# Re-staging of the differential-attention head pipeline into grouped steps, with a merged mask matmul and a new issue order in the forgetting-attention groups

A Trainium2 kernel in Tile, reviewed for correctness before it was run.

## The reference

~~~python
import math
import jax, jax.numpy as jnp
from jax import lax
import numpy as np
D_MODEL = 1024
BATCH = 1
SEQ = 256
DEPTH = 2
N_A_LAYERS = DEPTH // 2
N_B_LAYERS = DEPTH - N_A_LAYERS
HEAD_DIM = 64
A_HEADS = D_MODEL // (2 * HEAD_DIM)
A_VDIM = 2 * HEAD_DIM
A_QK_WIDTH = A_HEADS * 2 * HEAD_DIM
A_V_WIDTH = A_HEADS * A_VDIM
B_HEADS = D_MODEL // HEAD_DIM
B_WIDTH = B_HEADS * HEAD_DIM
FFN_HIDDEN = 256 * ((8 * D_MODEL // 3 + 255) // 256)
BLOCK_Q = 128
NUM_BUCKETS = 32
MAX_DISTANCE = 128
N_MOD = 9
EPS = 1e-6
kernel_name = "yoco_diffattn_fox_macaron_adaln"
def rms_norm(x, g):
    xf = x.astype(jnp.float32)
    y = xf * lax.rsqrt(jnp.mean(xf * xf, axis=-1, keepdims=True) + EPS)
    return (y * g.astype(jnp.float32)).astype(x.dtype)
def modulate(h, shift, scale):
    return h * (1 + scale[:, None, :]) + shift[:, None, :]
def swiglu(h, w_in, w_out):
    g, u = jnp.split(h @ w_in, 2, axis=-1)
    return (jax.nn.silu(g) * u) @ w_out
def t5_bucket(rel):
    n = jnp.maximum(rel, 0)
    max_exact = NUM_BUCKETS // 2
    nf = jnp.maximum(n, 1).astype(jnp.float32)
    large = max_exact + (jnp.log(nf / max_exact) / math.log(MAX_DISTANCE / max_exact)
                         * (NUM_BUCKETS - max_exact)).astype(jnp.int32)
    large = jnp.minimum(large, NUM_BUCKETS - 1)
    return jnp.where(n < max_exact, n, large)
def to_blocks(t):
    b, s = t.shape[:2]
    t = t.reshape((b, s // BLOCK_Q, BLOCK_Q) + t.shape[2:])
    return jnp.moveaxis(t, 1, 0)
def from_blocks(t):
    t = jnp.moveaxis(t, 0, 1)
    return t.reshape((t.shape[0], t.shape[1] * t.shape[2]) + t.shape[3:])
def lambda_init_fn(layer):
    return 0.8 - 0.6 * math.exp(-0.3 * layer)
def diff_attention(h, w_qkv, w_o, lam_params, subln_g, rel_bias, lambda_init):
    b, s, _ = h.shape
    qkv = h @ w_qkv
    q, k, v = jnp.split(qkv, [A_QK_WIDTH, 2 * A_QK_WIDTH], axis=-1)
    q = q.reshape(b, s, A_HEADS, 2, HEAD_DIM)
    k = k.reshape(b, s, A_HEADS, 2, HEAD_DIM)
    v = v.reshape(b, s, A_HEADS, A_VDIM)
    lf = lam_params.astype(jnp.float32)
    lam = jnp.exp(jnp.sum(lf[0] * lf[1])) - jnp.exp(jnp.sum(lf[2] * lf[3])) + lambda_init
    table = rel_bias.astype(jnp.float32)
    k_pos = jnp.arange(s)
    scale = HEAD_DIM ** -0.5
    def block(args):
        qb, blk = args
        q_pos = blk * BLOCK_Q + jnp.arange(BLOCK_Q)
        rel = q_pos[:, None] - k_pos[None, :]
        bias = jnp.take(table, t5_bucket(rel), axis=0)
        bias = jnp.transpose(bias, (2, 0, 1))[None, :, None]
        logits = jnp.einsum('bqhmd,bkhmd->bhmqk', qb, k).astype(jnp.float32) * scale + bias
        logits = jnp.where(rel >= 0, logits, -jnp.inf)
        p = jax.nn.softmax(logits, axis=-1)
        w = p[:, :, 0] - lam * p[:, :, 1]
        return jnp.einsum('bhqk,bkhe->bqhe', w.astype(v.dtype), v)
    nb = s // BLOCK_Q
    o = from_blocks(lax.map(block, (to_blocks(q), jnp.arange(nb))))
    o = rms_norm(o, subln_g) * (1 - lambda_init)
    return o.reshape(b, s, A_V_WIDTH) @ w_o
def shared_kv(x, c_act, kv_ada_w, kv_ada_b, kv_norm_g, kv_w, fgate_w, fgate_b):
    b, s, _ = x.shape
    shift, scale = jnp.split(c_act @ kv_ada_w + kv_ada_b, 2, axis=-1)
    h = modulate(rms_norm(x, kv_norm_g), shift, scale)
    k, v = jnp.split(h @ kv_w, 2, axis=-1)
    k = k.reshape(b, s, B_HEADS, HEAD_DIM)
    v = v.reshape(b, s, B_HEADS, HEAD_DIM)
    log_f = jax.nn.log_sigmoid((h @ fgate_w + fgate_b).astype(jnp.float32))
    F = jnp.cumsum(log_f, axis=1)
    return k, v, F
def forgetting_attention(h, w_q, w_o, k, v, F):
    b, s, _ = h.shape
    q = (h @ w_q).reshape(b, s, B_HEADS, HEAD_DIM)
    k_pos = jnp.arange(s)
    F_k = jnp.transpose(F, (0, 2, 1))
    scale = HEAD_DIM ** -0.5
    def block(args):
        qb, Fqb, blk = args
        q_pos = blk * BLOCK_Q + jnp.arange(BLOCK_Q)
        causal = q_pos[:, None] >= k_pos[None, :]
        decay = jnp.transpose(Fqb, (0, 2, 1))[..., None] - F_k[:, :, None, :]
        logits = jnp.einsum('bqhd,bkhd->bhqk', qb, k).astype(jnp.float32) * scale + decay
        logits = jnp.where(causal, logits, -jnp.inf)
        p = jax.nn.softmax(logits, axis=-1)
        return jnp.einsum('bhqk,bkhd->bqhd', p.astype(v.dtype), v)
    nb = s // BLOCK_Q
    o = from_blocks(lax.map(block, (to_blocks(q), to_blocks(F), jnp.arange(nb))))
    return o.reshape(b, s, B_WIDTH) @ w_o
def setup_inputs(seed: int = 0) -> dict:
    key = jax.random.key(seed)
    ks = jax.random.split(key, 21)
    f32 = jnp.float32
    D = D_MODEL
    def nrm(k, shape, std):
        return jax.random.normal(k, shape, f32) * std
    return {
        "x": nrm(ks[0], (BATCH, SEQ, D), 1.0),
        "c": nrm(ks[1], (BATCH, D), 1.0),
        "ada_w": nrm(ks[2], (DEPTH, D, N_MOD * D), 0.5 * D ** -0.5),
        "ada_b": nrm(ks[3], (DEPTH, N_MOD * D), 0.02),
        "norm_g": 1.0 + nrm(ks[4], (DEPTH, 3, D), 0.02),
        "ffn_w_in": nrm(ks[5], (DEPTH, 2, D, 2 * FFN_HIDDEN), D ** -0.5),
        "ffn_w_out": nrm(ks[6], (DEPTH, 2, FFN_HIDDEN, D), FFN_HIDDEN ** -0.5),
        "a_w_qkv": nrm(ks[7], (N_A_LAYERS, D, 2 * A_QK_WIDTH + A_V_WIDTH), D ** -0.5),
        "a_w_o": nrm(ks[8], (N_A_LAYERS, A_V_WIDTH, D), A_V_WIDTH ** -0.5),
        "a_lambda": nrm(ks[9], (N_A_LAYERS, 4, HEAD_DIM), 0.1),
        "a_subln_g": 1.0 + nrm(ks[10], (N_A_LAYERS, A_VDIM), 0.02),
        "rel_bias": nrm(ks[11], (NUM_BUCKETS, A_HEADS), 0.5),
        "kv_ada_w": nrm(ks[12], (D, 2 * D), 0.5 * D ** -0.5),
        "kv_ada_b": nrm(ks[13], (2 * D,), 0.02),
        "kv_norm_g": 1.0 + nrm(ks[14], (D,), 0.02),
        "kv_w": nrm(ks[15], (D, 2 * B_WIDTH), D ** -0.5),
        "fgate_w": nrm(ks[16], (D, B_HEADS), D ** -0.5),
        "fgate_b": jax.random.uniform(ks[17], (B_HEADS,), f32, minval=1.0, maxval=4.0),
        "b_w_q": nrm(ks[18], (N_B_LAYERS, D, B_WIDTH), D ** -0.5),
        "b_w_o": nrm(ks[19], (N_B_LAYERS, B_WIDTH, D), B_WIDTH ** -0.5),
        "final_g": 1.0 + nrm(ks[20], (D,), 0.02),
    }
def reference(x, c, ada_w, ada_b, norm_g, ffn_w_in, ffn_w_out, a_w_qkv, a_w_o, a_lambda,
              a_subln_g, rel_bias, kv_ada_w, kv_ada_b, kv_norm_g, kv_w, fgate_w, fgate_b,
              b_w_q, b_w_o, final_g):
    c_act = jax.nn.silu(c)
    k_sh = v_sh = F_sh = None
    for layer in range(DEPTH):
        if layer == N_A_LAYERS:
            k_sh, v_sh, F_sh = shared_kv(x, c_act, kv_ada_w, kv_ada_b, kv_norm_g, kv_w,
                                         fgate_w, fgate_b)
        mod = c_act @ ada_w[layer] + ada_b[layer]
        sh1, sc1, g1, sh2, sc2, g2, sh3, sc3, g3 = jnp.split(mod, N_MOD, axis=-1)
        h = modulate(rms_norm(x, norm_g[layer, 0]), sh1, sc1)
        x = x + 0.5 * g1[:, None, :] * swiglu(h, ffn_w_in[layer, 0], ffn_w_out[layer, 0])
        h = modulate(rms_norm(x, norm_g[layer, 1]), sh2, sc2)
        if layer < N_A_LAYERS:
            mix = diff_attention(h, a_w_qkv[layer], a_w_o[layer], a_lambda[layer],
                                 a_subln_g[layer], rel_bias, lambda_init_fn(layer))
        else:
            j = layer - N_A_LAYERS
            mix = forgetting_attention(h, b_w_q[j], b_w_o[j], k_sh, v_sh, F_sh)
        x = x + g2[:, None, :] * mix
        h = modulate(rms_norm(x, norm_g[layer, 2]), sh3, sc3)
        x = x + 0.5 * g3[:, None, :] * swiglu(h, ffn_w_in[layer, 1], ffn_w_out[layer, 1])
    return rms_norm(x, final_g)
_drawn_inputs = setup_inputs
def setup_inputs(seed=0):
    import zlib
    import numpy as np
    out = dict(_drawn_inputs(seed))
    spreads = {}
    factors = {'norm_g': 6.898,
     'a_lambda': 8.0,
     'a_subln_g': 8.0,
     'kv_ada_b': 8.0,
     'kv_norm_g': 8.0,
     'final_g': 2.95}
    for name, (base, spread) in spreads.items():
        noise = np.random.default_rng([zlib.crc32(name.encode()), seed]).standard_normal(out[name].shape)
        drawn = base * np.exp(spread * noise) if base else spread * noise
        out[name] = __import__('jax').numpy.asarray(drawn.astype(out[name].dtype))
    for name, factor in factors.items():
        out[name] = (out[name] * factor).astype(out[name].dtype)
    return out
~~~

## The kernel before

This version passed the check below.

Parts that the change does not touch are left out, as marked.

~~~python
import math
from contextlib import ExitStack
import numpy as np
import concourse.bass as bass
import concourse.tile as tile
from concourse import mybir
from concourse._compat import with_exitstack
F32 = mybir.dt.float32
F32R = mybir.dt.float32r
BF16 = mybir.dt.bfloat16
AF = mybir.ActivationFunctionType
ALU = mybir.AluOpType
PSUM = bass.MemoryType.PSUM
P = 128
D = 1024
S = 256
NC = D // P
HD = 64
AH = 8
BH = 16
FF = 2816
NG = FF // 256
NB = 32
EPS = 1e-6
NEG = -1.0e30
BIG = 3.0e38
LAMBDA_INIT = 0.8 - 0.6 * math.exp(-0.3 * 0)
K0 = 4
SX = S + 2
SP_ = 320
WB = 1088
CP_SLACK = 0.3
SUB_SLACK = 0.2
FULL = 3
CREDIT = 6.0
CP_FIT = 0.9
DVE_FIT = 0.6
NFILL = 1
TAIL = 4
PACE = [0.62, 0.74, 0.62, 0.38, 0.76, 0, 0.74]
NRAW = 6
NLO = 5
NHI = 6
V_NORM = 0
V_KVN = 48
V_FIN = 56
V_SUB = 64
V_ADAB = 65
class InOrder:
    ready = {}
    fixed, rate = {}, {}
    def __init__(self, tc, engine, fixed, rate):
        self.tc, self.engine = tc, engine
        self.fixed, self.rate = fixed, rate
        self.t = 0.0
        self.fill = None
        self.busy = False
    def plainly(self, f):
        busy, self.busy = self.busy, True
        f()
        self.busy = busy
    def __getattr__(self, name):
        f = getattr(self.engine, name)
        def call(*args, **kw):
            aps = [v for v in (*args, *kw.values()) if hasattr(v, "tensor")]
            if aps:
                names = [(v.tensor.name, v.offset if v.tensor.name[:2] in ("HH", "HL", "x_", "mo") else 0) for v in aps]
                cost = self.fixed + self.rate * math.prod(aps[0].shape[1:])
                if aps[1:] and aps[1].dtype == F32:
                    cost *= {"matmul": 4, "transpose": 2}.get(name, 1)
                start = max(InOrder.ready.get(n, 0.0) for n in names[name == "matmul":])
                if self.fill and not self.busy:
                    self.busy = True
                    self.fill(start)
                    self.busy = False
                self.t = max(self.t, start) + cost
                if name == "dma_start":
                    InOrder.ready[names[0]] = self.t + 2.0
                else:
                    outs = [names[0]] + ([(kw["accum_out"].tensor.name, 0)] if kw.get("accum_out") is not None else [])
                    for n in outs:
                        InOrder.ready[n] = self.t + 0.06
            else:
# ... lines 84 to 87 left out
def trunk(ctx, tc, a, out):
# ... lines 89 to 94 left out
    cp_ = ctx.enter_context(tc.tile_pool(name="cp", bufs=1))
    rp = ctx.enter_context(tc.tile_pool(name="rp", bufs=NRAW))
    wp = ctx.enter_context(tc.tile_pool(name="wp", bufs=NHI))
    ap_ = ctx.enter_context(tc.tile_pool(name="ap", bufs=3))
    kp = ctx.enter_context(tc.tile_pool(name="kp", bufs=2))
    pp = ctx.enter_context(tc.tile_pool(name="pp", bufs=1, space=PSUM))
    def mmbank(name):
        return pp.tile([P, 512], F32, tag="mm", name=name, bufs=4)
    def sbank(name):
        return pp.tile([P, 512], F32, tag="s", name=name, bufs=2)
    def abank(name):
        return pp.tile([P, 512], F32, tag="ta", name=name)
    def bbank(name):
        return pp.tile([P, 512], F32, tag="tb", name=name)
    mm = pe.matmul
    crow = ap_.tile([P, 2, D], F32, tag="ada", name="crow").rearrange("p a b -> p (a b)")
    sp.dma_start(crow[:1, :D], a["c"])
    dve.memset(crow[:1, D:D + P], 1.0)
    vecs = cp_.tile([P, a["vecs"].shape[1]], F32, name="vecs")
    act.dma_start(vecs, a["vecs"])
    xx = cp_.tile([P, NC, S], F32, name="x")
# ... lines 116 to 118 left out
    ones = cp_.tile([P, P], F32, name="ones")
    dve.memset(ones, 1.0 / D)
    eps = cp_.tile([P, 1], F32, name="eps")
    dve.memset(eps, EPS)
    half = cp_.tile([P, 2], F32, name="half")
    dve.memset(half, -0.5)
    one = cp_.tile([P, 1], F32, name="one")
    dve.memset(one, 1.0)
    cact = cp_.tile([P, D], F32, name="cact")
    small = cp_.tile([P, 24], F32, name="small")
    nmods = [0]
    modall = cp_.tile([P, 33, NC], F32, name="modall")
# ... lines 131 to 143 left out
    ada_at = {}
    for u, pair in enumerate(ada_list):
        for m, j in pair:
            ada_at[m] = u + 1
    ada_tiles = []
    ada_done = [0]
    def ada_dma(pieces=1):
# ... lines 151 to 153 left out
        t = ap_.tile([P, 2, D], F32, tag="ada", name="ada")
# ... lines 155 to 157 left out
        else:
            for i in range(2):
                sp.dma_start(t[:, i], a["ada"][u][:, i * D:(i + 1) * D])
        ada_tiles.append(t)
    def ada_block():
        u, i = divmod(ada_done[0], 2)
# ... lines 164 to 167 left out
        m, j = ada_list[u][i]
        if m not in mods:
            mods[m] = [mod_col(), None]
        mt = mods[m][0]
        col = V_ADAB + 2 * u + i
        dve.tensor_tensor_reduce(
            t[:, i], t[:, i], cact, 1.0, vecs[:, col:col + 1], ALU.mult, ALU.add,
            accum_out=mt[:, j:j + 1])
        kind = m[1] % 3 if m[0] != "kv" else m[1]
        if kind != 0 and m[1] != 5:
            if mods[m][1] is None:
                mods[m][1] = mod_col()
            mx = mods[m][1]
            js = (j, j + 1) if m == (0, 1) else ((j - 3, j + 1) if j % 4 == 3 else None)
            if js is not None:
                js = slice(*js)
                if kind == 1:
                    gc = V_KVN if m[0] == "kv" else V_NORM + (m[0] * 3 + m[1] // 3) * NC
                    dve.scalar_tensor_tensor(
                        mx[:, js], mt[:, js], 1.0, vecs[:, gc + js.start:gc + js.stop],
                        op0=ALU.add, op1=ALU.mult)
                else:
                    dve.tensor_scalar_mul(mx[:, js], mt[:, js], 0.5)
# ... lines 191 to 205 left out
    add_ffn(0, 0)
    stream += [(a["wqk"][u], 2048, 1024) for u in range(2)]
    stream += [(a["wv"][u], 2048, 1024) for u in range(4)]
    stream += [(a["wqk"][u], 2048, 1024) for u in range(2, AH)]
    stream += [(a["wo"][u], 2048, 1024) for u in range(4)]
# ... lines 211 to 233 left out
    def w_dma(count=NRAW):
        while count and len(raws) < min(len(pieces), len(los) + NRAW):
            count -= 1
            src, c0, n, _ = pieces[len(raws)]
            raw = rp.tile([P, 1024], F32, tag="raw", name="raw")
# ... lines 239 to 242 left out
    def cp_part():
# ... lines 244 to 247 left out
        wh = wp.tile([P, WB], F32R, tag="wh", name="wh")[:, shift.get(u, 0):]
        act.plainly(lambda: act.copy(wh[:, :n], raw[:, :n]))
        his.append(wh)
    def sub_part():
# ... lines 252 to 256 left out
        wl = wp.tile([P, WB], F32R, tag="wl", name="wl", bufs=NLO)[:, shift.get(u, 0):]
# ... lines 258 to 263 left out
    def ahead():
        return len(his) - begun[0]
    def take(src, split=False):
        u = taken[0]
        assert stream[u][0].tensor.name.endswith(src), (stream[u][0].tensor.name, src)
# ... lines 269 to 337 left out
    HH = cp_.tile([P, NC, SP_], F32R, name="HH")
    HL = cp_.tile([P, NC, SP_], F32R, name="HL")
# ... lines 340 to 347 left out
    def x_update(n, ps, gate, nxt, acc_eng):
        dve.scalar_tensor_tensor(x[n], ps, gate[:, n:n + 1], x[n], op0=ALU.mult, op1=ALU.add)
        hh, hl = hn[n]
        if nxt is not None:
            A = mods[nxt[0]][1]
            act.activation(hh, x[n], AF.Copy, scale=A[:, n:n + 1])
        sq = kp.tile([P, S], F32, tag="sq", name=f"sq{n}")
# ... lines 355 to 358 left out
        def second():
# ... lines 360 to 364 left out
            elif n < NC - 1:
                t = kp.tile([P, S], F32, tag="acc", name="acc", bufs=1) if n == 1 else acc[0]
# ... lines 367 to 371 left out
    def rstd_of(then=None, parts=None):
# ... lines 373 to 376 left out
        r0 = kp.tile([P, S], F32, tag="r0", name="r0", bufs=1)
# ... lines 378 to 380 left out
        ra = kp.tile([P, S], F32, tag="ra", name="ra", bufs=1)
# ... lines 382 to 385 left out
    def make_h(k, r, m):
        A, sh = mods[m[0]][1], mods[m[1]][0]
        t = kp.tile([P, S], F32, tag="ht", name=f"ht{k}")
# ... lines 389 to 408 left out
    def late_cols(banks):
        c = kp.tile([P, 4], F32, tag="lcol", name="lcol")
# ... lines 411 to 413 left out
    def late_pairs(src, dsts, m, then):
        pb = []
        def out(i):
            c = late_cols(pb[i])
            for b in range(2):
                t = kp.tile([P, S], F32, tag="sq", name="lt")
# ... lines 420 to 440 left out
    def ffn(l, i, kind, m, nxt, at=2):
        hid = []
        nhid = [0]
        def hid_out(hf):
            j = nhid[0]
            nhid[0] += 1
            hh = cp_.tile([P, 512], F32R, tag=f"hidh{j}", name=f"hidh{j}")
            hl = cp_.tile([P, 512], F32R, tag=f"hidl{j}", name=f"hidl{j}")
# ... lines 449 to 451 left out
        def evac(pg, pu):
            sg = kp.tile([P, 512], F32, tag="w512a", name="sg")
            act.activation(sg, pg, AF.Silu)
            def second():
                hf = kp.tile([P, 512], F32, tag="w512b", name="hf")
# ... lines 457 to 492 left out
        elif kind == "late":
# ... lines 494 to 508 left out
            sg = kp.tile([P, 512], F32, tag="w512a", name="sg")
            hf = kp.tile([P, 512], F32, tag="w512b", name="hf")
            cols = []
            def late_out(b):
# ... lines 513 to 515 left out
                t = kp.tile([P, S], F32, tag="sq", name=f"lt{b}")
# ... lines 517 to 543 left out
        for n in range(NC):
# ... lines 545 to 547 left out
            for hf in range(2):
                blk = take("wout")
                for kk in range(11):
# ... lines 551 to 556 left out
                    mm3(po, blk(kk * P), (hh[:, o:o + 256], hl[:, o:o + 256]), k == 0, k == 21)
                    if kk in (1, 4, 6, 9):
                        run_laters()
            need(gate)
            if nxt is not None:
                need(nxt[0]) if n >= 4 else None
            if n == NC - 1 and nxt is not None:
                need(*nxt)
                shift_cols(nxt)
            def upd(n=n, po=po):
                f = x_update(n, po, mods[gate][1], nxt, dve)
                later(1, f)
            if n < NC - 1:
# ... lines 570 to 575 left out
    class OutProj:
# ... lines 577 to 581 left out
        def steps(self):
            k = self.k
            self.k += 1
            if k == 0:
                self.banks = [mmbank(f"pw{b}") for b in range(4)]
            if k % 2 == 0:
                self.blk = take("wo")
            for n in range(NC):
                mm3(self.out(n), self.blk((k % 2) * D + n * P), self.o[k], k == 0 and n < 4, False)
                yield (k % 2) * 8 + n, 16
        def finish(self, gate, nxt):
            blk = take("wo", True)
            need(gate, *nxt)
            shift_cols(nxt)
            table(AF.Abs_reciprocal_sqrt)
            f = None
            for n in range(NC):
                for kk in range(2):
                    mm3(self.out(n), blk(kk * D + n * P), self.o[6 + kk], False, kk == 1)
                g = x_update(n, self.out(n), mods[gate][0], nxt, nc.gpsimd)
                if f:
                    f()
                f = g
            f()
    def v_proj(src, dst):
        for nh in range(2):
            banks = [mmbank(f"pv{t}") for t in range(2)]
            for kh in range(2):
                blk = take(src)
                for kk in range(4):
                    k = kh * 4 + kk
                    wh, wl = blk(kk * 512, 512)
                    hh, hl = hn[k]
                    for t in range(2):
                        ts = slice(t * P, t * P + P)
                        mm(banks[t], hh[:, ts], wh, start=k == 0, stop=False)
                        mm(banks[t], hh[:, ts], wl, start=False, stop=False)
                        mm(banks[t], hl[:, ts], wh, start=False, stop=k == NC - 1)
                        work(256)
                    if k == NC - 1:
                        for t in range(2):
                            act.copy(dst[t][nh], banks[t])
                    yield kk, 4
    def pair_proj(src, dst, name):
        pq = mmbank(name)
        blk = take(src)
        for k in range(NC):
            for b in range(2):
                mm3(pq[:, b * 256:b * 256 + 256], blk(k * 256 + b * P), hn[k],
                    k == 0 and b == 0, k == NC - 1)
            if k == NC - 1:
                act.copy(dst, pq)
            yield k, NC
    def ticked(gen):
# ... lines 636 to 647 left out
    for i in range(2):
        mm(pc[i], crow[:1, D:D + P], crow[:1, i * 512:(i + 1) * 512], start=True, stop=True)
    for k in range(0, NC, 2):
        sq = kp.tile([P, 512], F32, tag="w512a" if k % 4 else "w512b", name=f"sqs{k}")
        act.activation(sq, xx[:, k:k + 2].rearrange("p a b -> p (a b)"), AF.Square)
        sq4.append(sq)
    for i in range(2):
        act.activation(cact[:, i * 512:(i + 1) * 512], pc[i], AF.Silu)
# ... lines 656 to 658 left out
    sqa = kp.tile([P, S], F32, tag="sq", name="sqa")
# ... lines 660 to 664 left out
    UW = 383
    late = {}
    def constants():
        o = P + 2 * S
        tri = cp_.tile([P, o], F32, name="tri")
        sp.dma_start(tri, a["misc"][:, :o])
        late["ident"], late["cmask"], late["ub"] = tri[:, :P], tri[:, P:P + S], tri[:, P + S:]
        raw = ap_.tile([P, 2, D], F32, tag="ada", name="misc").rearrange("p a b -> p (a b)")
        sp.dma_start(raw[:, o:a["misc"].shape[1]], a["misc"][:, o:])
        hot, umask, relb = raw[:NB, o:o + UW], raw[:AH, o + UW:o + 2 * UW], raw[:NB, o + 2 * UW:o + 2 * UW + AH]
        o += 2 * UW + AH
        def bias():
            pb = abank("pb")
            mm(pb[:AH, :UW], relb, hot, start=True, stop=True)
            ut = kp.tile([AH, UW], F32, tag="w512b", name="ut")
            dve.tensor_tensor(ut, umask, pb[:AH, :UW], op=ALU.add)
            udram = tc.dram_tile([AH, UW], F32, name="udram")
            nc.gpsimd.dma_start(udram, ut)
            skew = tc.dram_tile([AH, P, UW], F32, name="skew")
            for hd in range(AH):
                nc.gpsimd.dma_start(skew[hd], bass.AP(udram.tensor, udram.offset + hd * UW, [[0, P], [1, UW]]))
            late["skew"] = skew
            ls = small[:, :2]
            lj = kp.tile([P, HD], F32, tag="w512a", name="lj")
            for i in range(2):
                q = o + 2 * i * HD
                dve.tensor_tensor_reduce(lj, raw[:, q:q + HD], raw[:, q + HD:q + 2 * HD], 1.0, 0.0,
                                         ALU.mult, ALU.add, accum_out=ls[:, i:i + 1])
            act.activation(ls, ls, AF.Exp)
            nlam = small[:, 2:3]
            dve.scalar_tensor_tensor(nlam, ls[:, 1:2], -LAMBDA_INIT, ls[:, 0:1],
                                     op0=ALU.add, op1=ALU.subtract)
            subg = small[:, 8:9]
            dve.tensor_scalar_mul(subg, vecs[:, V_SUB:V_SUB + 1], 1.0 - LAMBDA_INIT)
            late["nlam"], late["subg"] = nlam, subg
        later(10, bias)
    QT = ((0, 128), (128, 256))
    pace[0] = PACE[0]
    ffn(0, 0, rstd, ((0, 1), (0, 0)), ((0, 4), (0, 3)))
    ident, cmask, ub, skew, nlam, subg = (late[n] for n in ("ident", "cmask", "ub", "skew", "nlam", "subg"))
    def attention_a():
        va = [[cp_.tile([P, 512], F32, tag=f"hidl{2 * t + nh}", name=f"va{t}{nh}") for nh in range(2)]
              for t in range(2)]
        ohs = [cp_.tile([P, 512], F32R, tag=f"hidh{j}", name=f"oh{j}") for j in range(4)]
        ols = [cp_.tile([P, 512], F32R, tag=f"hidl{4 + j}", name=f"ol{j}") for j in range(4)]
        o = [(ohs[hd // 2][:, (hd % 2) * 256:(hd % 2) * 256 + 256],
              ols[hd // 2][:, (hd % 2) * 256:(hd % 2) * 256 + 256]) for hd in range(AH)]
        def qk_tile(hd):
            return kp.tile([P, 512], F32, tag="w512a", name=f"qk{hd}")
        qk = [qk_tile(0), qk_tile(1)]
        gs = {}
        def load_g(hd):
            g = cp_.tile([P, S], F32, tag=("hidh10", "hidl10")[hd % 2], name=f"g{hd}")
            nc.gpsimd.dma_start(g, bass.AP(skew.tensor, skew.offset + hd * P * UW + 127, [[UW - 1, P], [1, S]]))
            gs[hd] = g
        late_pairs("wqk", qk, ((0, 4), (0, 3)), AF.Exp)
        load_g(0)
        load_g(1)
        op = OutProj(o)
        st, sms = {}, {}
        def scores(hd):
            g = gs[hd]
            nl = []
            nm = kp.tile([P, 4], F32, tag="nm", name=f"nm{hd}")
            sm = kp.tile([P, 4], F32, tag="sm", name=f"sm{hd}")
            sb = [sbank(f"s{hd}_{m}") for m in range(2)]
            for qt, (c0, w) in enumerate(QT):
                for m in range(2):
                    rows = slice(m * HD, m * HD + HD)
                    mm(sb[m][:, c0:c0 + w], qk[hd][rows, qt * P:qt * P + P], qk[hd][rows, 256:256 + w],
                       start=True, stop=True)
            for m in range(2):
                s = sb[m]
                n_ = cp_.tile([P, 384], F32, tag=f"hidh{4 + 2 * (hd % 2) + m}", name=f"nl{hd}_{m}")
                nl.append(n_)
                for qt, (c0, w) in enumerate(QT):
                    cc = 2 * m + qt
                    dve.tensor_tensor_reduce(
                        n_[:, c0:c0 + w], s[:, c0:c0 + w], g[:, S - w:], -0.125, BIG,
                        ALU.add, ALU.min, accum_out=nm[:, cc:cc + 1])
                    act.activation(n_[:, c0:c0 + w], n_[:, c0:c0 + w], AF.Exp,
                                   bias=nm[:, cc:cc + 1], scale=-1.0,
                                   accum_out=sm[:, cc:cc + 1])
            st[hd], sms[hd] = nl, sm
        def combine(hd):
            nl, sm = st[hd], sms[hd]
            rs = kp.tile([P, 4], F32, tag="rs", name=f"rs{hd}")
            dve.reciprocal(rs, sm)
            dve.tensor_scalar(rs[:, 2:4], rs[:, 2:4], nlam, None, op0=ALU.mult)
            for qt, (c0, w) in enumerate(QT):
                cs = slice(c0, c0 + w)
                dve.tensor_scalar(nl[1][:, cs], nl[1][:, cs], rs[:, 2 + qt:3 + qt], None, op0=ALU.mult)
                dve.scalar_tensor_tensor(nl[0][:, cs], nl[0][:, cs], rs[:, qt:qt + 1], nl[1][:, cs],
                                         op0=ALU.mult, op1=ALU.add)
            st[hd] = nl[0]
            if hd + 2 < AH:
                load_g(hd + 2)
        def weights_t(hd):
            pw = abank(f"pw{hd}")
            wt = cp_.tile([P, 384], F32, tag=f"hidh{8 + hd % 2}", name=f"wt{hd}")
            for b in range(3):
                pe.transpose(pw[:, b * P:b * P + P], st[hd][:, b * P:b * P + P], ident)
            act.copy(wt, pw[:, :384])
            st[hd] = wt
        def values(hd):
            po = bbank(f"po{hd}")
            wt = st[hd]
            vs = slice((hd % 4) * P, (hd % 4) * P + P)
            v0, v1 = va[0][hd // 4][:, vs], va[1][hd // 4][:, vs]
            mm(po[:, 0:P], wt[:, 0:P], v0, start=True, stop=True)
            mm(po[:, P:2 * P], wt[:, P:2 * P], v0, start=True, stop=False)
            mm(po[:, P:2 * P], wt[:, 2 * P:3 * P], v1, start=False, stop=True)
            on = kp.tile([P, 256], F32, tag="w512b", name=f"on{hd}")
            ss = kp.tile([P, 2], F32, tag="ss", name=f"ss{hd}")
            for qt in range(2):
                act.activation(on[:, qt * P:qt * P + P], po[:, qt * P:qt * P + P], AF.Square,
                               accum_out=ss[:, qt:qt + 1])
            st[hd] = (po, on, ss)
        def inv_rms(hd):
            ss = st[hd][2]
            dve.tensor_scalar(ss, ss, 1.0 / P, EPS, op0=ALU.mult, op1=ALU.add)
            nc.gpsimd.tensor_tensor(ss, ss, half, op=ALU.pow)
        def scale_o(hd):
            po, on, ss = st[hd]
            for qt in range(2):
                act.activation(on[:, qt * P:qt * P + P], po[:, qt * P:qt * P + P], AF.Copy,
                               scale=ss[:, qt:qt + 1])
            st[hd] = on
        def out_t(hd):
            pz = bbank(f"pz{hd}")
            for qt in range(2):
                pe.transpose(pz[:, qt * P:qt * P + P], st[hd][:, qt * P:qt * P + P], ident)
            oh, ol = o[hd]
            act.activation(oh, pz[:, :256], AF.Identity, scale=subg)
            return lambda: dve.scalar_tensor_tensor(ol, pz[:, :256], subg, oh.bitcast(F32),
                                                    op0=ALU.mult, op1=ALU.subtract)
        def outs():
            for _ in range(6):
                yield from op.steps()
        outs = outs()
        def step(fill, n=1):
            for _ in range(n * 2 if fill is outs else n):
                i, m = next(fill)
        vp = v_proj("wv", va)
        for i, (kk, n) in enumerate(vp):
            run_laters()
            if i == 8:
                scores(0)
            if i == 10:
                combine(0)
        for hd in range(1, AH + 1):
            if hd + 1 < AH:
                qk.append(qk_tile(hd + 1))
                fill = pair_proj("wqk", qk[hd + 1], f"pqk{hd + 1}")
            else:
                fill = outs
            step(fill)
            ol_of = None
            if hd >= 2:
                ol_of = out_t(hd - 2)
            step(fill)
            if ol_of:
                ol_of()
            step(fill)
            weights_t(hd - 1)
            step(fill)
            if hd < AH:
                scores(hd)
            step(fill)
            values(hd - 1)
            inv_rms(hd - 1)
            if hd < AH:
                combine(hd)
            step(fill)
            scale_o(hd - 1)
            step(fill, 2)
        step(outs, TAIL)
        out_t(AH - 1)()
        mode[0] = "fill"
        step(outs, 8 - TAIL)
        return op
    pace[0] = PACE[1]
    op = attention_a()
    op.finish((0, 5), ((0, 7), (0, 6)))
    pace[0] = PACE[2]
    ffn(0, 1, "late", ((0, 7), (0, 6)), (("kv", 1), ("kv", 0)), at=3)
    kT = [cp_.tile([P, 512], F32, name=f"kT{j}") for j in range(4)]
    vb = [[cp_.tile([P, 512], F32, name=f"vb{t}{nh}") for nh in range(2)] for t in range(2)]
    fg = kp.tile([P, NC, BH], F32, tag="acc", name="fg", bufs=1)
    nc.gpsimd.dma_start(fg, a["fgw"])
    fb = cp_.tile([BH, 1], F32, name="fb")
    nc.gpsimd.dma_start(fb, a["fgb"])
    fgs = []
    for i in range(2):
        ks = slice(4 * i, 4 * i + 4)
        fgh = cp_.tile([P, 4, P], F32R, name=f"fgh{i}", tag=f"hidh{i}")
        fgl = cp_.tile([P, 4, P], F32R, name=f"fgl{i}", tag=f"hidl{i}")
        nc.gpsimd.memset(fgh.bitcast(F32), 0.0)
        nc.gpsimd.memset(fgl.bitcast(F32), 0.0)
        act.copy(fgh[:, :, :BH], fg[:, ks])
        dve.tensor_tensor(fgl[:, :, :BH], fg[:, ks], fgh[:, :, :BH].bitcast(F32), op=ALU.subtract)
        fgs += [(fgh[:, k], fgl[:, k]) for k in range(4)]
    pace[0] = PACE[3]
    rstd = late_pairs("wkk", kT, (("kv", 1), ("kv", 0)), AF.Exp)
    ticked(pair_proj("wkk", kT[2], "pk2"))
    pz = sbank("pzf")[:, :S]
    for k in range(NC):
        mm3(pz, fgs[k], hn[k], k == 0, k == NC - 1)
    z = kp.tile([BH, S], F32, tag="w512a", name="z")
    act.activation(z, pz[:BH], AF.Identity, bias=fb)
    z1 = kp.tile([BH, S], F32, tag="w512b", name="z1")
    act.activation(z1, z, AF.Abs)
    act.activation(z1, z1, AF.Exp, scale=-1.0)
    act.activation(z1, z1, AF.Ln, bias=one[:BH])
    lf = kp.tile([BH, S], F32, tag="w512a", name="lf")
    later(3, lambda: dve.scalar_tensor_tensor(lf, z, 0.0, z1, op0=ALU.min, op1=ALU.subtract))
    ticked(pair_proj("wkk", kT[3], "pk3"))
    nm_ = ((1, 1), (1, 0))
    mh = None
    for i, (kk, n) in enumerate(v_proj("wkv", vb)):
# ... lines 885 to 887 left out
        if i == 1:
# ... lines 889 to 891 left out
            lft = kp.tile([P, 2 * BH], F32, tag="lft", name="lft", bufs=1)
            act.copy(lft, plf[:, :2 * BH])
        if i == 3:
            pF = bbank("pF")
            mm(pF[:, 0:BH], ub[:, :P], lft[:, :BH], start=True, stop=True)
            mm(pF[:, BH:2 * BH], ub[:, P:], lft[:, :BH], start=True, stop=False)
            mm(pF[:, BH:2 * BH], ub[:, :P], lft[:, BH:], start=False, stop=True)
            Fq = cp_.tile([P, 72], F32, name="Fq")[:, :2 * BH]
            act.copy(Fq, pF[:, :2 * BH])
            pFk = abank("pFk")
            mm(pFk[:BH, P:S], lft[:, BH:], ub[:, :P], start=True, stop=False, skip_group_check=True)
            mm(pFk[:BH, :S], lft[:, :BH], ub, start=False, stop=True, skip_group_check=True)
            fk = kp.tile([BH, S], F32, tag="w512b", name="fk")
            act.activation(fk, pFk[:BH, :S], AF.Copy, scale=-1.0)
            fdram = tc.dram_tile([BH, S], F32, name="fdram")
            nc.gpsimd.dma_start(fdram, fk)
# ... lines 908 to 915 left out
    def attention_b():
        ohs = [cp_.tile([P, 512], F32R, tag=f"hidh{j}", name=f"obh{j}") for j in range(4)]
        ols = [cp_.tile([P, 512], F32R, tag=f"hidl{4 + j}", name=f"obl{j}") for j in range(4)]
        o = [(ohs[c // 2][:, (c % 2) * 256:(c % 2) * 256 + 256],
              ols[c // 2][:, (c % 2) * 256:(c % 2) * 256 + 256]) for c in range(NC)]
        q = [cp_.tile([P, 512], F32, tag=f"hidl{j}", name=f"q{j}") for j in range(4)]
        gs, ds, sms = {}, {}, {}
        identr = cp_.tile([P, P], F32R, tag="hidl8", name="identr")
        maskr = cp_.tile([P, P], F32R, tag="hidl9", name="maskr")
        def load_g(c):
            g = cp_.tile([P, 512], F32, tag=("hidh10", "hidl10")[c % 2], name=f"fkb{c}")
            nc.gpsimd.dma_start(g, bass.AP(fdram.tensor, fdram.offset + 2 * c * S, [[0, P], [1, 2 * S]]))
            gs[c] = g
        def decay(c):
            for m in range(2):
                hd = 2 * c + m
                d = cp_.tile([P, 384], F32, tag=f"hidh{4 + hd % 4}", name=f"d{hd}")
                for qt, (c0, w) in enumerate(QT):
                    nc.gpsimd.tensor_scalar(d[:, c0:c0 + w], gs[c][:, m * S:m * S + w],
                                            Fq[:, qt * BH + hd:qt * BH + hd + 1], None, op0=ALU.add)
                ds[hd] = d
            if c + 2 < BH // 2:
                load_g(c + 2)
        late_pairs("wq", q[:2], ((1, 4), (1, 3)), AF.Exp)
        act.copy(identr, ident)
        act.copy(maskr, cmask[:, P:])
        for c in range(2):
            load_g(c)
        decay(0)
        op = OutProj(o)
        st = {}
        mode[0] = "fill"
        NP = BH // 2
        def scores(c, sb):
            cb = (c % 2) * 256
            for m in range(2):
                for qt, c0 in enumerate((0, 256)):
                    mm(sb[m][:, c0:c0 + P], identr, maskr, start=qt == 0, stop=False, skip_group_check=True)
            for qt, (c0, w) in enumerate(QT):
                for m in range(2):
                    rows = slice(m * HD, m * HD + HD)
                    mm(sb[m][:, c0:c0 + w], q[c // 2][rows, cb + qt * P:cb + qt * P + P],
                       kT[c // 2][rows, cb:cb + w], start=False, stop=qt == 1, skip_group_check=True)
        def exps(c, sb):
            nm = kp.tile([P, 4], F32, tag="nm", name=f"nmb{c}")
            sm = kp.tile([P, 4], F32, tag="sm", name=f"smb{c}")
            for m in range(2):
                d = ds[2 * c + m]
                for qt, (c0, w) in enumerate(QT):
                    cc = 2 * qt + m
                    dve.tensor_tensor_reduce(
                        d[:, c0:c0 + w], sb[m][:, c0:c0 + w], d[:, c0:c0 + w], -0.125, BIG,
                        ALU.add, ALU.min, accum_out=nm[:, cc:cc + 1])
                    act.activation(d[:, c0:c0 + w], d[:, c0:c0 + w], AF.Exp,
                                   bias=nm[:, cc:cc + 1], scale=-1.0, accum_out=sm[:, cc:cc + 1])
            sms[c] = sm
        def weights_t(c, ta, tb):
            for j in range(6):
                d, b = ds[2 * c + j // 3], j % 3
                pe.transpose(ta[:, j * P:j * P + P] if j < 4 else tb[:, (j - 4) * P:(j - 3) * P],
                             d[:, b * P:b * P + P], ident)
        def weights_out(c, ta, tb):
            w0 = cp_.tile([P, 512], F32, tag="hidh8", name=f"wta{c}")
            w1 = cp_.tile([P, 256], F32, tag="hidh9", name=f"wtb{c}")
            act.copy(w0, ta)
            dve.tensor_copy(w1, tb[:, :256])
            st[c] = [w0[:, j * P:j * P + P] for j in range(4)] + [w1[:, j * P:j * P + P] for j in range(2)]
        def values(c, po):
            for m in range(2):
                hd = 2 * c + m
                wt = st[c][3 * m:3 * m + 3]
                vs = slice((hd % 8) * HD, (hd % 8) * HD + HD)
                v0, v1 = vb[0][hd // 8][:, vs], vb[1][hd // 8][:, vs]
                mm(po[:, m * HD:m * HD + HD], wt[0], v0, start=True, stop=True)
                mm(po[:, P + m * HD:P + m * HD + HD], wt[1], v0, start=True, stop=False)
                mm(po[:, P + m * HD:P + m * HD + HD], wt[2], v1, start=False, stop=True)
        def divide(c, po):
            rs = kp.tile([P, 4], F32, tag="rs", name=f"rsb{c}")
            dve.reciprocal(rs, sms[c])
            on = kp.tile([P, 256], F32, tag="w512b", name=f"onb{c}")
            dve.tensor_tensor(on.rearrange("p (g d) -> p g d", g=4), po.rearrange("p (g d) -> p g d", g=4),
                              rs.rearrange("p (g o) -> p g o", o=1).to_broadcast([P, 4, HD]), op=ALU.mult)
            st[c] = on
        def out_t(c, pz):
            for qt in range(2):
                pe.transpose(pz[qt], st[c][:, qt * P:qt * P + P], ident)
        def out_split(c, pz):
            oh, ol = o[c]
            for qt in range(2):
                act.copy(oh[:, qt * P:qt * P + P], pz[qt])
            for qt in range(2):
                qs = slice(qt * P, qt * P + P)
                dve.tensor_tensor(ol[:, qs], pz[qt], oh[:, qs].bitcast(F32), op=ALU.subtract)
        def group(t):
            cs, cw, cv, co = (c if 0 <= c < NP else None for c in (t, t - 1, t - 2, t - 3))
            sb = [sbank(f"sb{t}_{m}") for m in range(2)] if cs is not None or co is not None else None
            ta = abank(f"wa{t}") if cw is not None else None
            tb = bbank(f"wb{t}") if cw is not None or cv is not None else None
            if cs is not None:
                scores(cs, sb)
            if cw is not None:
                weights_t(cw, ta, tb)
            if cv is not None:
                values(cv, tb[:, 256:])
            if co is not None:
                pz = [sb[m][:, 384:] for m in range(2)]
                out_t(co, pz)
            if cw is not None:
                weights_out(cw, ta, tb)
            if cv is not None:
                divide(cv, tb[:, 256:])
            if cs is not None:
                exps(cs, sb)
            if co is not None:
                out_split(co, pz)
            if t + 1 < NP:
                decay(t + 1)
        def fills():
            for j in (2, 3):
                for _ in pair_proj("wq", q[j], f"pq{j}"):
                    yield
                    yield
            for _ in range(6):
                for _ in op.steps():
                    yield
        fill = fills()
        for t in range(NP + 3):
            group(t)
            for _ in range(8 if t < 4 else 7 if t < 9 else 6):
                next(fill, None)
        for _ in fill:
            pass
        return op
    pace[0] = PACE[5]
    op = attention_b()
    op.finish((1, 5), ((1, 7), (1, 6)))
    pace[0] = PACE[6]
    ffn(1, 1, "late", ((1, 7), (1, 6)), None, at=3)
    y = xx
    r = rstd_of()
    rb = r.rearrange("p (o t) -> p o t", o=1).to_broadcast([P, 2, S])
    for k in range(0, NC, 2):
        dve.tensor_tensor(y[:, k:k + 2], y[:, k:k + 2], rb, op=ALU.mult)
        (sp, act)[k // 2 % 2].dma_start(out[:, k:k + 2], y[:, k:k + 2])
def _constants():
# ... lines 1061 to 1077 left out
def _layout(x, c, ada_w, ada_b, norm_g, ffn_w_in, ffn_w_out, a_w_qkv, a_w_o, a_lambda,
# ... lines 1079 to 1090 left out
    def unit(b0, b1, v0, v1):
        ada.append(cat([b0, b1], axis=1))
        adab.extend([v0, v1])
    def ada_sec(wT, bb, sec):
# ... lines 1095 to 1116 left out
    for l in range(2):
        for i in range(2):
# ... lines 1119 to 1122 left out
            n = w.shape[2]
            win.append(w.reshape(2, 4, P, n, 512).transpose(3, 0, 2, 1, 4).reshape(2 * n, P, 2048))
    r["win"] = cat(win, axis=0)
    r["wout"] = ffn_w_out.reshape(4, 2, 11, P, NC, P).transpose(0, 4, 1, 3, 2, 5).reshape(64, P, 11 * P)
# ... lines 1127 to 1132 left out
    w = a_w_qkv[0]
    qk = cat([w[:, :D].reshape(NC, P, AH, P), w[:, D:2 * D].reshape(NC, P, AH, P)], axis=3)
    r["wqk"] = qk.transpose(2, 1, 0, 3).reshape(AH, P, 2048)
    r["wv"] = vmat(w[:, 2 * D:])
    r["wo"] = cat([kouter(a_w_o[0]), kouter(b_w_o[0])], axis=0)
    r["wkk"] = bpairs(kv_w[:, :D])
# ... lines 1139 to 1149 left out
def kernel(**inputs):
    import concourse.bacc as bacc
    from concourse.bass_utils import run_bass_kernel_spmd
    arrays = _layout(**{k: np.asarray(v) for k, v in inputs.items()})
    nc = bacc.Bacc("TRN2", target_bir_lowering=False, num_devices=1)
    a = {n: nc.dram_tensor("in_" + n, v.shape, mybir.dt.from_np(v.dtype), kind="ExternalInput").ap()
         for n, v in arrays.items()}
    out = nc.dram_tensor("out", (P, NC, S), F32, kind="ExternalOutput").ap()
# ... lines 1158 to 1163 left out
~~~

## The change

The first attention is rewritten as a software pipeline like the second one. `group(t)` issues scores for head t, weight transposes for t-1, values for t-2 and output transposes for t-3, and `after(t)` does the combine and the RMS scaling. Values and output transposes now share one PSUM bank, and projection matmuls fill the gaps. In the second attention the two diagonal mask matmuls of a bank become one 256-column matmul with a broadcast operand. Exponentials and output splits are issued ahead of the weight copies and the division, and the fill counts per group are set explicitly.

~~~diff
--- before.py
+++ after.py
@@ -35,9 +35,8 @@
 CREDIT = 6.0
 CP_FIT = 0.9
 DVE_FIT = 0.6
 NFILL = 1
-TAIL = 4
 PACE = [0.62, 0.74, 0.62, 0.38, 0.76, 0, 0.74]
 NRAW = 6
 NLO = 5
 NHI = 6
@@ -722,18 +721,20 @@
         load_g(1)
         op = OutProj(o)
         st, sms = {}, {}
         def scores(hd):
-            g = gs[hd]
-            nl = []
-            nm = kp.tile([P, 4], F32, tag="nm", name=f"nm{hd}")
-            sm = kp.tile([P, 4], F32, tag="sm", name=f"sm{hd}")
             sb = [sbank(f"s{hd}_{m}") for m in range(2)]
             for qt, (c0, w) in enumerate(QT):
                 for m in range(2):
                     rows = slice(m * HD, m * HD + HD)
                     mm(sb[m][:, c0:c0 + w], qk[hd][rows, qt * P:qt * P + P], qk[hd][rows, 256:256 + w],
                        start=True, stop=True)
+            return sb
+        def exps(hd, sb):
+            g = gs[hd]
+            nl = []
+            nm = kp.tile([P, 4], F32, tag="nm", name=f"nm{hd}")
+            sm = kp.tile([P, 4], F32, tag="sm", name=f"sm{hd}")
             for m in range(2):
                 s = sb[m]
                 n_ = cp_.tile([P, 384], F32, tag=f"hidh{4 + 2 * (hd % 2) + m}", name=f"nl{hd}_{m}")
                 nl.append(n_)
@@ -760,21 +761,19 @@
             if hd + 2 < AH:
                 load_g(hd + 2)
         def weights_t(hd):
             pw = abank(f"pw{hd}")
-            wt = cp_.tile([P, 384], F32, tag=f"hidh{8 + hd % 2}", name=f"wt{hd}")
             for b in range(3):
                 pe.transpose(pw[:, b * P:b * P + P], st[hd][:, b * P:b * P + P], ident)
-            act.copy(wt, pw[:, :384])
-            st[hd] = wt
-        def values(hd):
-            po = bbank(f"po{hd}")
+            return pw
+        def values(hd, po):
             wt = st[hd]
             vs = slice((hd % 4) * P, (hd % 4) * P + P)
             v0, v1 = va[0][hd // 4][:, vs], va[1][hd // 4][:, vs]
             mm(po[:, 0:P], wt[:, 0:P], v0, start=True, stop=True)
             mm(po[:, P:2 * P], wt[:, P:2 * P], v0, start=True, stop=False)
             mm(po[:, P:2 * P], wt[:, 2 * P:3 * P], v1, start=False, stop=True)
+        def squares(hd, po):
             on = kp.tile([P, 256], F32, tag="w512b", name=f"on{hd}")
             ss = kp.tile([P, 2], F32, tag="ss", name=f"ss{hd}")
             for qt in range(2):
                 act.activation(on[:, qt * P:qt * P + P], po[:, qt * P:qt * P + P], AF.Square,
@@ -789,60 +788,69 @@
             for qt in range(2):
                 act.activation(on[:, qt * P:qt * P + P], po[:, qt * P:qt * P + P], AF.Copy,
                                scale=ss[:, qt:qt + 1])
             st[hd] = on
-        def out_t(hd):
-            pz = bbank(f"pz{hd}")
+        def out_t(hd, pz):
             for qt in range(2):
                 pe.transpose(pz[:, qt * P:qt * P + P], st[hd][:, qt * P:qt * P + P], ident)
+        def out_split(hd, pz):
             oh, ol = o[hd]
-            act.activation(oh, pz[:, :256], AF.Identity, scale=subg)
-            return lambda: dve.scalar_tensor_tensor(ol, pz[:, :256], subg, oh.bitcast(F32),
-                                                    op0=ALU.mult, op1=ALU.subtract)
+            act.activation(oh, pz, AF.Identity, scale=subg)
+            dve.scalar_tensor_tensor(ol, pz, subg, oh.bitcast(F32), op0=ALU.mult, op1=ALU.subtract)
+        def group(t):
+            hs, hw, hv, ho = (h if 0 <= h < AH else None for h in (t, t - 1, t - 2, t - 3))
+            bank = bbank(f"po{t}") if hv is not None or ho is not None else None
+            sb = scores(hs) if hs is not None else None
+            pw = weights_t(hw) if hw is not None else None
+            if hv is not None:
+                values(hv, bank[:, :256])
+            if ho is not None:
+                out_t(ho, bank[:, 256:])
+            if hw is not None:
+                wt = cp_.tile([P, 384], F32, tag=f"hidh{8 + hw % 2}", name=f"wt{hw}")
+                act.copy(wt, pw[:, :384])
+                st[hw] = wt
+            if hs is not None:
+                exps(hs, sb)
+            if hv is not None:
+                squares(hv, bank[:, :256])
+                inv_rms(hv)
+            if ho is not None:
+                out_split(ho, bank[:, 256:])
+        def after(t):
+            if t < AH:
+                combine(t)
+            if 0 <= t - 2 < AH:
+                scale_o(t - 2)
         def outs():
             for _ in range(6):
                 yield from op.steps()
         outs = outs()
-        def step(fill, n=1):
-            for _ in range(n * 2 if fill is outs else n):
-                i, m = next(fill)
-        vp = v_proj("wv", va)
-        for i, (kk, n) in enumerate(vp):
+        def step(n):
+            for _ in range(n):
+                next(outs)
+        for i, _ in enumerate(v_proj("wv", va)):
             run_laters()
-            if i == 8:
-                scores(0)
-            if i == 10:
-                combine(0)
-        for hd in range(1, AH + 1):
-            if hd + 1 < AH:
-                qk.append(qk_tile(hd + 1))
-                fill = pair_proj("wqk", qk[hd + 1], f"pqk{hd + 1}")
-            else:
-                fill = outs
-            step(fill)
-            ol_of = None
-            if hd >= 2:
-                ol_of = out_t(hd - 2)
-            step(fill)
-            if ol_of:
-                ol_of()
-            step(fill)
-            weights_t(hd - 1)
-            step(fill)
-            if hd < AH:
-                scores(hd)
-            step(fill)
-            values(hd - 1)
-            inv_rms(hd - 1)
-            if hd < AH:
-                combine(hd)
-            step(fill)
-            scale_o(hd - 1)
-            step(fill, 2)
-        step(outs, TAIL)
-        out_t(AH - 1)()
+            if i in (3, 9):
+                group(i // 6)
+            if i in (5, 11):
+                after(i // 6)
+        for t in range(2, AH):
+            qk.append(qk_tile(t))
+            for i, _ in enumerate(pair_proj("wqk", qk[t], f"pqk{t}")):
+                if t > 2 and i == 2:
+                    group(t - 1)
+                if t > 2 and i == 5:
+                    after(t - 1)
+        step(4)
+        group(AH - 1)
+        for t in range(AH - 1, AH + 2):
+            step(6)
+            after(t)
+            step(7)
+            group(t + 1)
         mode[0] = "fill"
-        step(outs, 8 - TAIL)
+        step(5)
         return op
     pace[0] = PACE[1]
     op = attention_a()
     op.finish((0, 5), ((0, 7), (0, 6)))
@@ -947,11 +955,12 @@
         mode[0] = "fill"
         NP = BH // 2
         def scores(c, sb):
             cb = (c % 2) * 256
+            m2 = maskr.rearrange("p (o k) -> p o k", o=1).to_broadcast([P, 2, P])
             for m in range(2):
-                for qt, c0 in enumerate((0, 256)):
-                    mm(sb[m][:, c0:c0 + P], identr, maskr, start=qt == 0, stop=False, skip_group_check=True)
+                diag = sb[m].rearrange("p (a b) -> p a b", b=256)[:, :, :P]
+                mm(diag, identr, m2, start=True, stop=False, skip_group_check=True)
             for qt, (c0, w) in enumerate(QT):
                 for m in range(2):
                     rows = slice(m * HD, m * HD + HD)
                     mm(sb[m][:, c0:c0 + w], q[c // 2][rows, cb + qt * P:cb + qt * P + P],
@@ -1019,16 +1028,16 @@
                 values(cv, tb[:, 256:])
             if co is not None:
                 pz = [sb[m][:, 384:] for m in range(2)]
                 out_t(co, pz)
+            if cs is not None:
+                exps(cs, sb)
+            if co is not None:
+                out_split(co, pz)
             if cw is not None:
                 weights_out(cw, ta, tb)
             if cv is not None:
                 divide(cv, tb[:, 256:])
-            if cs is not None:
-                exps(cs, sb)
-            if co is not None:
-                out_split(co, pz)
             if t + 1 < NP:
                 decay(t + 1)
         def fills():
             for j in (2, 3):
@@ -1038,12 +1047,12 @@
             for _ in range(6):
                 for _ in op.steps():
                     yield
         fill = fills()
-        for t in range(NP + 3):
+        for t, n in enumerate((10, 8, 8, 6, 7, 7, 7, 7, 7, 6, 5)):
+            for _ in range(n):
+                next(fill)
             group(t)
-            for _ in range(8 if t < 4 else 7 if t < 9 else 6):
-                next(fill, None)
         for _ in fill:
             pass
         return op
     pace[0] = PACE[5]
~~~

## The check

The check is the build for the chip, then a run in the instruction-level simulator with its race detector on. The run must end, and the outputs must be finite and agree with the reference within bounds. The ways it can end:

A. it passes
B. a data race: two accesses to the same memory (SBUF, PSUM or DRAM) that nothing orders, a PSUM bank conflict among them
C. a semaphore race: a wait that different increments can meet, or an increment or clear that is not ordered with a wait and can change what the wait sees
D. deadlock or hang: instructions wait on each other for ever, whether the build finds the cycle, the simulator stops, or the run times out
E. NaN or inf turns up in an output or on the way
F. wrong values: finite, but they differ from the reference by more than the check allows
G. a read of memory that was never written or still holds another tile's data, or an access out of bounds
H. the build refuses the kernel: no space, an operand or instruction that the hardware rules do not allow, or a check of the builder such as low-precision accumulation
I. the chip stops the program with an error

## The review, before the run

**Slot order of `sm` in attention_b (least trusted).**
- `exps` takes `sm = kp.tile([P, 4], F32, tag="sm", ...)`, and `kp` has two buffers. `divide(c)` reads `sms[c]` two groups later.
- Previously `divide(t-2)` came before `exps(t)`. Now `exps(t)` comes first, so the first write of `smb2` needs the slot of `smb0`, whose `dve.reciprocal(rs, sms[c])` stands later in the code.
- Under strict per-engine order this closes a cycle at t=3. The ACT exponentials wait for the reciprocal of `smb1`. The ACT `oh` copies stand behind them, DVE's `ol` subtraction waits for `oh`, and the reciprocal stands behind that subtraction.
- Tile does not need strict order. The blocked exponential waits while other ready work is scheduled.
- The reciprocal needs only `smb{t-2}`, complete since group t-2, and an `rs` slot freed by `divide(t-4)`. Neither depends on `exps(t)`, so there is no cycle in the data.
- `InOrder.__init__` keeps no last instruction, so the wrapper shows no chaining of an engine's calls. An ordering option in the omitted lines would turn this into a build deadlock.

**Other rotations in attention_b.**
- `nm` is used within one group.
- `d` tiles rotate on `hd % 4`. `decay(t+1)` follows `weights_t(t-1)`.
- `hidh8/9` are rewritten after `values` has read them.
- `onb` is read by `out_t` before the next `divide`.

**Mask matmul.**
- `diag` is [P, 2, 128] with stride 256, and `m2` is [P, 2, 128] with step 0. That is 256 columns in one bank.
- `start=True` clears the whole 2 KiB bank's written bits, as the Trainium skill's PSUM page states.
- Columns 0–127 and 256–383 hold the mask and accumulate. Columns 128–255 have clear bits, so the later `start=False` score matmul overwrites them, as before.
- Values and dtypes are the same, and the innermost run is contiguous. A builder objection to the zero step is a small risk.

**Fill counts in attention_b.**
- The tuple has 11 entries (NP+3) and sums to 78. `fills()` yields 32 + 48 = 80, so no `StopIteration`.
- Cumulative counts before groups 3 to 10 are 32, 39, 46, 53, 60, 67, 73, 78. Projection steps issued are therefore 0, 7, 14, 21, 28, 35, 41, 46.
- Step k needs `o[k]` from group k+3. At 14 the index is k=1 (written in group 4), at 35 it is k=4 (group 7), at 41 it is k=5 (group 8). All are written first.
- `q[2]` and `q[3]` are finished within 32 fills, before groups 4 and 6 read them.

**Fill counts in attention_a.**
- 4 + 3×(6+7) + 5 = 48, exactly six steps of eight.
- `o[4]` is written in group 7 and first used at yield 32. `o[5]` is written in group 8 and first used at yield 40. Both are safe.

**Coverage in attention_a.**
- Groups run 0, 1 (in `v_proj`), 2–6, 7, 8–10. `after` runs 0–9.
- Each head sees exps, combine, transpose, values, squares, scale, output in order.
- `values(0)` is in group 2, after `v_proj` has written all of `va`.

**Shared `tb` bank in attention_a.**
- All `values` accumulation groups close before the `out_t` transposes clear the bits.
- `scale_o(t-2)` reads the bank in `after(t)`, before group t+1 takes the next one. Tile orders same-bank accesses across engines.

**Other slots in attention_a.**
- `qk[t]` replaces `qk[t-2]`, whose scores were issued earlier.
- `nl`, `wt`, `on`, `ss`, `sm` and `g` each have their last reader before reuse.
- The four `mm` banks are claimed by `OutProj` only after the last `pair_proj`.

**Earlier `scores(0)`.** It now runs at i=3 instead of 8. The old attention_b called `group(0)` straight after the same `late_pairs`, so the first output is already written on return. `qk[1]` is read at i=9, and part of `late_pairs` is omitted, which leaves a little doubt.

**Numerics.** Formulas and dtypes are unchanged. No new manual semaphore appears.

Chances: A 0.58, B 0.02, C 0.01, D 0.27, E 0.01, F 0.03, G 0.03, H 0.04, I 0.01.

Forecast: A.

## The result

The version deadlocked.

~~~text
DeadlockException: Deadlock detected!
Tile raw_9757 (needed by I-9758, InstDMACopy from kernel.py::84) is waiting for a slot of tag 'raw' (without tag= or offset=, a tile's tag is its name) of pool 'rp' (bufs=6); all of that tag's slots are held by raw_9333, raw_9474, raw_9524, raw_9541, raw_9600, raw_9639.
Tile fkb7_9823 (needed by I-9824, InstDMACopy from kernel.py::935) is waiting for a slot of tag 'hidl10' of pool 'cp' (bufs=1); all of that tag's slots are held by fkb5_9665.
Tile d10_9817 (needed by I-9818, InstTensorScalarPtr from kernel.py::942) is waiting for a slot of tag 'hidh6' of pool 'cp' (bufs=1); all of that tag's slots are held by d6_9659.
Tile d11_9820 (needed by I-9821, InstTensorScalarPtr from kernel.py::942) is waiting for a slot of tag 'hidh7' of pool 'cp' (bufs=1); all of that tag's slots are held by d7_9662.
Tile smb3_9711 (needed by I-9713, InstActivation from kernel.py::84) is waiting for a slot of tag 'sm' of pool 'kp' (bufs=2); all of that tag's slots are held by smb1_9560, smb2_9636.
Tile d12_9898 (needed by I-9899, InstTensorScalarPtr from kernel.py::942) is waiting for a slot of tag 'hidh4' of pool 'cp' (bufs=1); all of that tag's slots are held by d8_9732.
Tile d13_9901 (needed by I-9902, InstTensorScalarPtr from kernel.py::942) is waiting for a slot of tag 'hidh5' of pool 'cp' (bufs=1); all of that tag's slots are held by d9_9735.
If the tiles on a line above must be live at the same time, raise bufs= for their tag or give some of them another tag.
  line 1167, in kernel: with tile.TileContext(nc) as tc:
~~~

## The repair

A later version passed the same check. Against the failing version:

~~~diff
--- before.py
+++ after.py
@@ -961,19 +961,19 @@
                 diag = sb[m].rearrange("p (a b) -> p a b", b=256)[:, :, :P]
                 mm(diag, identr, m2, start=True, stop=False, skip_group_check=True)
             for qt, (c0, w) in enumerate(QT):
                 for m in range(2):
                     rows = slice(m * HD, m * HD + HD)
                     mm(sb[m][:, c0:c0 + w], q[c // 2][rows, cb + qt * P:cb + qt * P + P],
                        kT[c // 2][rows, cb:cb + w], start=False, stop=qt == 1, skip_group_check=True)
         def exps(c, sb):
             nm = kp.tile([P, 4], F32, tag="nm", name=f"nmb{c}")
-            sm = kp.tile([P, 4], F32, tag="sm", name=f"smb{c}")
+            sm = kp.tile([P, 4], F32, tag="smb", name=f"smb{c}", bufs=3)
             for m in range(2):
                 d = ds[2 * c + m]
                 for qt, (c0, w) in enumerate(QT):
                     cc = 2 * qt + m
                     dve.tensor_tensor_reduce(
                         d[:, c0:c0 + w], sb[m][:, c0:c0 + w], d[:, c0:c0 + w], -0.125, BIG,
                         ALU.add, ALU.min, accum_out=nm[:, cc:cc + 1])
                     act.activation(d[:, c0:c0 + w], d[:, c0:c0 + w], AF.Exp,
                                    bias=nm[:, cc:cc + 1], scale=-1.0, accum_out=sm[:, cc:cc + 1])
~~~

## Why

**The fault.** In attention_b, `sm = kp.tile([P, 4], F32, tag="sm", name=f"smb{c}")` has the two slots of `kp`. The change moves `exps(cs, sb)` and `out_split(co, pz)` ahead of `divide(cv, tb[:, 256:])` in `group(t)`. `exps(t)` first writes `smb{t}`. `divide(t-2)` is the last reader of `smb{t-2}`, through `dve.reciprocal(rs, sms[c])`.

**Code order around group 3**, with trips taken from the tile names:
- `smb1` is written in `exps(1)`, group 1.
- `smb2` is written in `exps(2)`, group 2.
- `smb3` is first written in `exps(3)`, group 3.
- `smb1` is last read in `divide(1)`, group 3, after `exps(3)`.
- `smb2` is last read in `divide(2)`, group 4.

At `exps(3)` three tiles are live against two slots. The message says this: `smb3_9711`, needed by an `InstActivation`, waits while `smb1_9560` and `smb2_9636` hold the tag. The waiter comes before the read that would free its slot.

**Why it cannot get out.** By data alone the reciprocal of `smb1` could run early, so an order between instructions must close the cycle. Program order on ACT and on DVE does so:
- On ACT, the `oh` copies of `out_split(0)` follow the exponentials of `exps(3)`.
- On DVE, the reciprocal follows the `ol` subtractions of `out_split(0)`, and these read `oh`.
- So the exponential waits for the reciprocal, the reciprocal for `ol`, `ol` for `oh`, and `oh` for the exponential.

Group 2 fits this reading. `smb2` also needed a slot freed later in the code, that of `smb0`. But group 2 has no `out_split` (`co` is None), so DVE could reach the reciprocal while ACT waited. The stall at `smb3`, not `smb2`, is what program order predicts.

**The other lines of the message** follow from the stall:
- `d10` and `d11` need the tags of `d6` and `d7`, which `exps(3)` and then `weights_t(3)` must finish with.
- `fkb7` needs the slot of `fkb5`, which `decay(5)` reads when it writes `d10` and `d11`.
- `d12` and `d13` need the slots of `d8` and `d9`, which belong to c=4.
- `raw_9757` waits for a slot held by one of six earlier raw weight tiles. Their consumers include the wrapped `act.copy(wh[:, :n], raw[:, :n])`. Which consumer is stuck is not shown.

**The repair.** `tag="smb", ..., bufs=3` is the only changed line in attention_b's `exps`, and it is a cure. `smb3` can now take the slot of `smb0`, whose reader `divide(0)` stands in group 2, before `exps(3)`. In general `exps(c)` waits for `divide(c-3)`, which is in group c-1. The new tag gives attention_b three slots of its own, apart from attention_a's `sm` tiles. Putting `divide` back ahead of `exps`, as in the version before, should also work with two slots (not run).

**Not involved.** The merged mask matmul, the fill counts and the regrouped attention_a stand unchanged in the version that passed.

**Not settled.** The lines that would impose program order are left out, so that order is inferred. A weight conversion on DVE that waits for an ACT copy could close the same cycle in place of `ol`.

## On a chip

The build stops, so no program reaches a chip. A program with two slots, this order on each engine and a wait guarding the reuse of the slot would hang there too: the Trainium skill's PSUM page describes the ScalarE and VectorE queues as strict FIFO, so the exponential would wait for a reciprocal queued behind work that waits for ScalarE. This rests on that page and on the inferred issue order; it was not run.

## The review in hindsight

The review found the tag, the trip and the whole cycle at t=3, named the place least trusted, and gave D 0.27, but forecast A. The step that went wrong is "Tile does not need strict order. The blocked exponential waits while other ready work is scheduled." This took for granted that the scheduler was free to lift the reciprocal over `ol`.

The support offered was "`InOrder.__init__` keeps no last instruction, so the wrapper shows no chaining of an engine's calls." The lines that could chain calls are left out, and missing them is no fault. The visible signs pointed the other way, though. The class is named `InOrder`, and its constructor stores `self.tc`, which no printed line of the class uses.

The count needed no hidden line: three `sm` tiles live at `exps(3)` against two slots, with the freeing read later in the code. The earlier order, `divide` before `exps`, had kept the live count at two. The checks of the mask matmul, fill counts and attention_a were borne out by the repaired version.

## What to carry to other kernels

When stages of a software pipeline are reordered inside a group, recount the live tiles of every tag from the first write to the last read across trips, and compare with `bufs`. If the read that frees a slot now stands after the write that needs it, do not lean on the scheduler to lift it: follow each engine's program order for a cross-engine cycle, and where one closes, add a slot or move the read, then check again. Check the first trip on which all stages are active, since here the trip before it got through with the same shortage.
